# A change to a kernel

A Trainium2 kernel in Tile. Each change is traced through the code before it is run; then its result is given, and at the end why.

## The inputs

From the reference program:

~~~python
D_MODEL = 2048
BATCH = 1
SEQ = 512
DEPTH = 1
HEAD_DIM = 128
D_ATTN = D_MODEL // 2
N_ATTN_HEADS = D_ATTN // HEAD_DIM
D_GMLP = D_MODEL - D_ATTN
N_GMLP_HEADS = D_GMLP // HEAD_DIM
D_MIX = D_ATTN + D_GMLP
CHUNK = 128
Q_BLOCK = 128
D_FF = 4 * D_MODEL
D_IN_PROJ = 3 * D_ATTN + N_ATTN_HEADS + 2 * D_GMLP
EPS = 1e-6
kernel_name = "hymba_fox_gmlp_hybrid_block"
_first_inputs = setup_inputs
_narrow_inputs = setup_inputs
~~~

The reference program's inputs, by name, type and shape:

~~~text
x: float32 [1, 512, 2048]
norm_mix_g: float32 [1, 2048]
w_in: float32 [1, 2048, 5128]
b_f: float32 [1, 8]
gmlp_ln_g: float32 [1, 1024]
gmlp_ln_b: float32 [1, 1024]
w_s: float32 [1, 8, 128, 128]
b_s: float32 [1, 8, 128]
attn_out_g: float32 [1, 1024]
gmlp_out_g: float32 [1, 1024]
w_out: float32 [1, 2048, 2048]
norm_ffn_g: float32 [1, 2048]
w_ff1: float32 [1, 2048, 8192]
w_ff2: float32 [1, 8192, 2048]
norm_final_g: float32 [2048]
~~~

## The kernel

This version passes the check below. Parts that the changes do not touch are left out, as marked.

~~~python
import math
from contextlib import ExitStack
import concourse.bass as bass
from concourse import mybir
from concourse.masks import make_identity
from concourse._compat import with_exitstack
F32 = mybir.dt.float32
F32R = mybir.dt.float32r
BF16 = mybir.dt.bfloat16
AF = mybir.ActivationFunctionType
ALU = mybir.AluOpType
AX = mybir.AxisListType
PE = mybir.EngineType.PE
P = 128
D = 2048
S = 512
NT = S // P
KT = D // P
DA = 1024
H = 8
DFF = 8192
NU = DFF // 512
# ... lines 23 to 25 left out
MASKED = -1.0e30
G_MIX, G_OUT, G_FFN, B_S, B_F, G_LAST = 0, 16, 32, 48, 56, 57
AHEAD = 3
@with_exitstack
def hybrid_block(ctx, tc, xT, win, wf_in, wout, w1, w2, cols_in, ln_in, ws_in, out):
    nc = tc.nc
    const = ctx.enter_context(tc.tile_pool(name="const", bufs=1))
# ... lines 33 to 52 stand in the diff
        return ps_mm.tile([P, 512], F32, tag="mm", name=name)
    def ax(name, which=0):
        return ps_ax.tile([P, 512], F32, tag=f"ax{which}", name=name)
    def f(ap):
        return ap.bitcast(F32)
    warm = t2("warm").bitcast(BF16)[:, 0:512]
    nc.vector.memset(warm, 0.0)
    nc.scalar.copy(sm.tile([P, 1], F32, tag="rs", name="act_warm"), warm[:, 0:1])
# ... lines 61 to 66 left out
    one_col = const.tile([P, 1], F32, name="one_col")
    nc.gpsimd.memset(one_col, 1.0)
    mask = const.tile([P, P], F32, name="mask")
    nc.gpsimd.memset(mask, 0.0)
    nc.gpsimd.affine_select(out=mask, in_=mask, pattern=[[-1, P]], compare_op=ALU.is_ge,
                            fill=MASKED, base=0, channel_multiplier=1)
    cols = const.tile([P, 73], F32, name="cols")
# ... lines 74 to 81 stand in the diff
    def load_x(k, n, eng=None):
        (eng or nc.sync).dma_start(out=xr[k // 4][:, k % 4:k % 4 + n, :], in_=xT[k:k + n].rearrange("k p c -> p k c"))
    def split_x(k):
        t = xr[k // 4][:, k % 4, :]
        nc.scalar.copy(xh[k], t)
        nc.vector.tensor_tensor(xl[k], t, f(xh[k]), ALU.subtract)
    def square_x(k):
        t = xr[k // 4][:, k % 4, :]
        if k == 0:
            nc.scalar.activation(ss1, t, AF.Square)
        else:
            nc.scalar.activation(t, t, AF.Square)
            nc.gpsimd.tensor_tensor(ss1, ss1, t, ALU.add)
# ... lines 95 to 102 stand in the diff
        inv_root(r, pr[:, 0:NT], n, NT)
    def spread_parts(r, name):
        dg, dh, dl = t2(f"dg_{name}"), t2(f"dh_{name}", F32R), t2(f"dl_{name}", F32R)
        for tb in range(NT):
            nc.vector.tensor_scalar(dg[:, tb * P:(tb + 1) * P], ident, r[:, tb:tb + 1], None, ALU.mult)
        nc.scalar.copy(dh, dg)
        nc.vector.tensor_tensor(dl, dg, f(dh), ALU.subtract)
        return dh, dl
    def spread(dst, dh, dl, name):
        pb = ax(f"pb_{name}", 1)
# ... lines 113 to 115 left out
    def mm3(ps, ah, al, bh, bl, start, stop):
        nc.tensor.matmul(ps, lhsT=ah, rhs=bh, start=start, stop=False)
        nc.tensor.matmul(ps, lhsT=ah, rhs=bl, start=False, stop=False)
        nc.tensor.matmul(ps, lhsT=al, rhs=bh, start=False, stop=stop)
    def split_w(raw, gcol, name, pool, tags):
        wh = pool.tile([P, 512], F32R, tag=tags[0], name=f"wh_{name}")
        wl = pool.tile([P, 512], F32R, tag=tags[1], name=f"wl_{name}")
        if gcol is None:
            nc.scalar.copy(wh, raw)
            nc.vector.tensor_tensor(wl, raw, f(wh), ALU.subtract)
        else:
            g = cols[:, gcol:gcol + 1]
            nc.scalar.activation(wh, raw, AF.Copy, scale=g)
            nc.vector.scalar_tensor_tensor(wl, raw, g, f(wh), ALU.mult, ALU.subtract)
        return wh, wl
    def load_pair(src, name, parts=1):
        raw = raw_pool.tile([P, 2, 512], F32, tag="raw", name=f"raw_{name}")
        flat = raw.rearrange("p a b -> p (a b)")
        for i in range(parts):
            c = slice(i * 1024 // parts, (i + 1) * 1024 // parts)
            nc.sync.dma_start(out=flat[:, c], in_=src[:, c])
        return raw
    units = []
    def unit(name, src, piece, nk, gcol, act, feature_major, done, pre=None, split=None, post=None):
        units.append(dict(name=name, src=src, piece=piece, nk=nk, gcol=gcol, act=act,
                          feature_major=feature_major, done=done, pre=pre, split=split,
                          post=post))
    tasks = []
    def start_task(gen, wait=1):
        tasks.append([wait, gen])
    def tick():
        for t in list(tasks):
            t[0] -= 1
            if t[0] <= 0:
                try:
                    t[0] = next(t[1])
                except StopIteration:
                    tasks.remove(t)
    def run_units():
        steps = [(u, k) for u in units for k in range(u["nk"])]
        ready, raws = {}, {}
        def prepare(i):
            u, k = steps[i]
            if u["pre"]:
                u["pre"](k)
            if k % 2 == 0:
                raws[0] = load_pair(u["src"][u["piece"] + k // 2], f"{u['name']}_{k}", 2 if u["pre"] and i == 0 else 1)
            if u["split"]:
                u["split"](k)
            ready[i] = split_w(raws[0][:, k % 2, :], None if u["gcol"] is None else u["gcol"] + k,
                               f"{u['name']}_{k}", w_pool, ("wh", "wl"))
            if u["post"]:
                u["post"](k)
        n = 0
        for i, (u, k) in enumerate(steps):
# ... lines 171 to 175 left out
            wh, wl = ready.pop(i)
            ah, al = u["act"](k)
            for m in range(4):
                c = slice(m * P, (m + 1) * P)
                first, last = k == 0, k == u["nk"] - 1
# ... lines 181 to 188 left out
    def xact(k):
# ... lines 190 to 198 left out
    def v_done(half):
        def done(ps):
            vh, vl = s8(f"vh{half}", F32R), s8(f"vl{half}", F32R)
            for tb in range(NT):
                r = r1[:, tb:tb + 1]
                nc.scalar.activation(vh[:, tb, :], ps[tb], AF.Copy, scale=r)
                nc.vector.scalar_tensor_tensor(vl[:, tb, :], ps[tb], r, f(vh[:, tb, :]), ALU.mult, ALU.subtract)
            v_half[half] = (vh, vl)
            if half == 0:
                gates()
# ... lines 209 to 266 left out
    attn_h, attn_l = [None] * 2, [None] * 2
    def qk_done(u):
        def done(ps):
            qkh, qkl = s8(f"qkh{u}", F32R), s8(f"qkl{u}", F32R)
            for m in range(4):
                t = t2(f"qkt{u}_{m}")
                nc.vector.scalar_tensor_tensor(t, ps[m], 1.0 / math.sqrt(128.0) if m < 2 else 1.0, rB,
                                               ALU.mult, ALU.mult)
                nc.scalar.copy(qkh[:, m, :], t)
                nc.vector.tensor_tensor(qkl[:, m, :], t, f(qkh[:, m, :]), ALU.subtract)
            qk[u] = (qkh, qkl)
            heads.append(2 * u)
            heads.append(2 * u + 1)
# ... lines 280 to 288 left out
    def head_task(h):
# ... lines 290 to 297 left out
        nFk, nFm = t2(f"nFk{h}"), t2(f"nFm{h}")
        nc.scalar.copy(nFk, pB)
        nc.vector.tensor_tensor(nFm.rearrange("p (t c) -> p t c", c=P), pB.rearrange("p (t c) -> p t c", c=P),
                                mask.unsqueeze(1).broadcast_to([P, NT, P]), ALU.add)
        p = {}
        def scores(qb):
            n = (qb + 1) * P
            q = slice(qb * P, n)
            pS = ax(f"pS{h}_{qb}")
            mm3(pS[:, 0:n], qkh[:, i, q], qkl[:, i, q], qkh[:, 2 + i, 0:n], qkl[:, 2 + i, 0:n], True, True)
            p[qb] = t2(f"p{h}_{qb}")
            mx = sm.tile([P, 2], F32, tag="mx", name=f"mx{h}_{qb}")
            m = mx[:, 0:1]
            if qb:
                nc.vector.tensor_tensor_reduce(p[qb][:, 0:qb * P], pS[:, 0:qb * P], nFk[:, 0:qb * P], 1.0, -3.0e38,
                                               ALU.add, ALU.max, accum_out=m)
            nc.vector.tensor_tensor_reduce(p[qb][:, q], pS[:, q], nFm[:, q], 1.0, m if qb else -3.0e38,
                                           ALU.add, ALU.max, accum_out=mx[:, 1:2])
            nFc = nFq[:, qb, h:h + 1]
            nc.vector.tensor_scalar(m, mx[:, 1:2], nFc, None, ALU.subtract)
            nc.vector.tensor_scalar(m, m, -1.0, nFc, ALU.mult, ALU.subtract)
            rs = sm.tile([P, 1], F32, tag="rs", name=f"rs{h}_{qb}")
            nc.scalar.activation(p[qb][:, 0:n], p[qb][:, 0:n], AF.Exp, bias=m, accum_out=rs)
            nc.vector.reciprocal(rs, rs)
            nc.vector.tensor_scalar(p[qb][:, 0:n], p[qb][:, 0:n], rs, None, ALU.mult)
        def transposes(qb):
            q = slice(qb * P, (qb + 1) * P)
            pT = ax(f"pT{h}_{qb}", 1)
            for kb in range(qb + 1):
                nc.tensor.transpose(pT[:, kb * P:(kb + 1) * P], p[qb][:, kb * P:(kb + 1) * P], ident)
            pTv = pT.rearrange("p (k c) -> p k c", c=P)[:, 0:qb + 1, :]
            nc.scalar.copy(pth[:, 0:qb + 1, q], pTv)
            nc.vector.tensor_tensor(ptl[:, 0:qb + 1, q], pTv, f(pth[:, 0:qb + 1, q]), ALU.subtract)
        scores(0)
        yield 1
        scores(1)
# ... lines 334 to 340 stand in the diff
        transposes(1)
        yield 1
        transposes(2)
        yield 1
        transposes(3)
        yield 3
        vh, vl = v_half[h // 4]
        pO = ax(f"pO{h}", 1)
        for kb in range(NT):
            c = slice(kb * P, S)
            mm3(pO[:, c], vh[:, kb, hc], vl[:, kb, hc], pth[:, kb, c], ptl[:, kb, c], kb == 0, kb == NT - 1)
        if h % 4 == 0:
            attnT[h // 4] = s8(f"attnT{h // 4}")
        a = attnT[h // 4][:, h % 4, :]
        nc.scalar.copy(a, pO)
        if h == 0:
            attnT["ss"] = const.tile([P, 512], F32, tag="ssum", name="ssa")
            nc.gpsimd.tensor_tensor(attnT["ss"], a, a, ALU.mult)
        else:
            sq = t2(f"sqa{h}")
            nc.gpsimd.tensor_tensor(sq, a, a, ALU.mult)
            nc.gpsimd.tensor_tensor(attnT["ss"], attnT["ss"], sq, ALU.add)
        if h == H - 1:
            yield 3
            r = sm.tile([P, NT], F32, tag="rt", name="rt_attn")
            sum_inv_root(r, attnT["ss"], DA, "attn")
            parts = spread_parts(r, "attn")
            yield 5
# ... lines 369 to 375 stand in the diff
                yield 1
    def gelu_take(ps, dst):
        for tb in range(NT):
            nc.scalar.activation(dst[:, tb, :], ps[tb], AF.Copy, scale=r1[:, tb:tb + 1])
    def gelu_twice(z, name):
        w = t2(f"w{name}")
        nc.scalar.activation(w, z, AF.Square)
        nc.vector.scalar_tensor_tensor(w, w, 1.0 / GELU_B, z, ALU.add, ALU.mult)
        nc.scalar.activation(w, w, AF.Tanh, scale=GELU_C * GELU_B)
        nc.vector.scalar_tensor_tensor(z, w, 1.0, z, ALU.add, ALU.mult)
# ... lines 386 to 390 left out
    def spatial_weight(h):
        ws = sm.tile([P, P], F32, tag="sel", name=f"ws{h}", bufs=2)
        wsh = sm.tile([P, P], F32R, tag="wsh", name=f"wsh{h}", bufs=2)
        wsl = sm.tile([P, P], F32R, tag="wsl", name=f"wsl{h}", bufs=2)
# ... lines 395 to 397 left out
        nc.scalar.copy(wsh, ws)
        nc.vector.tensor_tensor(wsl, ws, f(wsh), ALU.subtract)
        gate_w[h] = wsh, wsl
    def zv_done(c):
        def done(ps):
            gv[c] = s8(f"gv{c}")
            gelu_take(ps, gv[c])
            start_task(zv_task(c))
        return done
    def zv_task(c):
        if c == 0:
            gate_w["ln"] = s8("ln")
            nc.scalar.dma_start(out=gate_w["ln"], in_=ln_in.broadcast_to([P, 4, 512]))
        for tb in range(NT):
            gelu_twice(gv[c][:, tb, :], f"zv{c}_{tb}")
            nc.vector.bn_stats(bn[:, tb, c, :], gv[c][:, tb, :])
            yield 1
# ... lines 415 to 420 left out
        yield 1
        for cc in range(2):
            gvh[cc], gvl[cc] = s8(f"gvh{cc}", F32R), s8(f"gvl{cc}", F32R)
            for tb in range(NT):
                g = gv[cc][:, tb, :]
                nc.vector.scalar_tensor_tensor(g, g, mv[:, tb, 0:1], ln[:, cc, :], ALU.subtract, ALU.mult)
                nc.vector.scalar_tensor_tensor(g, g, rstd[:, tb:tb + 1], ln[:, 2 + cc, :], ALU.mult, ALU.add)
                nc.scalar.copy(gvh[cc][:, tb, :], g)
                nc.vector.tensor_tensor(gvl[cc][:, tb, :], g, f(gvh[cc][:, tb, :]), ALU.subtract)
                yield 1
    ssg = const.tile([P, NT, 2], F32, name="ssg")
    rg = const.tile([P, NT], F32, name="rg")
    rG = const.tile([P, 512], F32, tag="rB", name="rG")
# ... lines 434 to 442 stand in the diff
            h = 4 * c + j
            hc = slice(j * P, (j + 1) * P)
            pm = ax(f"pm{h}").rearrange("p (t c) -> p t c", c=P)
            wsh, wsl = gate_w[h]
            mm3(pm, wsh, wsl, gvh[c][:, :, hc], gvl[c][:, :, hc], True, True)
            nc.vector.scalar_tensor_tensor(u[:, :, hc], pm, cols[:, B_S + h:B_S + h + 1], u[:, :, hc],
                                           ALU.add, ALU.mult)
        def turn(j):
            if j == 0:
                gm_h[c], gm_l[c] = s8(f"gh{c}", F32R), s8(f"gl{c}", F32R)
            pg = ax(f"pg{c}_{j}", 1 - j % 2)
            for tb in range(NT):
                nc.tensor.transpose(pg[:, tb * P:(tb + 1) * P], u[:, tb, j * P:(j + 1) * P], ident)
            nc.scalar.copy(gm_h[c][:, j, :], pg)
            nc.vector.tensor_tensor(gm_l[c][:, j, :], pg, f(gm_h[c][:, j, :]), ALU.subtract)
        for tb in range(NT):
            gelu_twice(u[:, tb, :], f"zu{c}_{tb}")
            spatial_weight(4 * c + tb) if tb < 2 else None
            yield 1
        yield 2
        mix(0)
        spatial_weight(4 * c + 2)
        yield 1
        mix(1)
        spatial_weight(4 * c + 3)
        yield 2
        mix(2)
        yield 1
# ... lines 471 to 474 left out
        yield 2
        turn(1)
        yield 1
        turn(2)
        for tb in range(NT):
            nc.scalar.activation(t2(f"sqg{c}_{tb}"), u[:, tb, :], AF.Square, accum_out=ssg[:, tb, c:c + 1])
        if c == 1:
            nc.vector.tensor_reduce(rg, ssg, axis=AX.X, op=ALU.add)
            inv_root(rg, rg, DA, NT, 4.0 * EPS)
            parts = spread_parts(rg, "gm")
        yield 1
        turn(3)
        if c == 1:
            yield 4
            spread(rG, *parts, "gm")
# ... lines 490 to 518 stand in the diff
                else:
# ... lines 520 to 525 stand in the diff
    r2 = const.tile([P, NT], F32, name="r2")
    x2d = [dram.tile([P, NT, 512], F32, name=f"x2d{c}") for c in range(4)]
# ... lines 528 to 534 stand in the diff
            nc.sync.dma_start(out=x2d[c][:, :, m * P:(m + 1) * P], in_=xt.rearrange("p (t c) -> p t c", c=P))
# ... lines 536 to 651 stand in the diff
        def prepare(i):
# ... lines 653 to 671 stand in the diff
        def add_ps(c, op=ALU.add):
            def how(t, ps):
# ... lines 674 to 697 stand in the diff
            a = acc[th, q]
            for t in range(2):
                tb = 2 * th + t
                nc.vector.scalar_tensor_tensor(a[:, t, :], a[:, t, :], r2[:, tb:tb + 1], x2l[:, t, :],
                                               ALU.mult, ALU.add)
                nc.scalar.activation(x2l[:, t, :], a[:, t, :], AF.Square, accum_out=sums[:, tb, q:q + 1])
        def finish(th):
            tbs = slice(2 * th, 2 * th + 2)
            r = rl[:, tbs]
            nc.vector.tensor_reduce(r, sums[:, tbs, :], axis=AX.X, op=ALU.add)
            inv_root(r, r, D, 2)
            for q in range(4):
                for t in range(2):
                    a, rt = acc[th, q][:, t, :], rl[:, 2 * th + t:2 * th + t + 1]
                    if t:
                        nc.scalar.activation(a, a, AF.Copy, scale=rt)
                    else:
# ... lines 715 to 721 stand in the diff
                        for t in range(2):
                            c = 2 * jj + j
                            nc.tensor.transpose(ps[:, j * 256 + t * P:j * 256 + (t + 1) * P],
                                                acc[th, q][:, t, c * P:(c + 1) * P], ident)
                    for j in range(2):
                        k = 4 * q + 2 * jj + j
                        g = cols[:, G_LAST + k:G_LAST + k + 1]
                        d = y[:, 2 * jj + j, :]
                        if j:
                            nc.vector.tensor_scalar(d, ps[:, 256:512], g, None, ALU.mult)
                        else:
                            nc.scalar.activation(d, ps[:, 0:256], AF.Copy, scale=g)
                nc.sync.dma_start(out=out[q * 512:(q + 1) * 512, th * 256:(th + 1) * 256].rearrange("(m p) c -> p m c", p=P),
                                  in_=y)
                if q == 1:
                    yield 1
        banks, kept = {}, {}
        def evacuate(x, p):
            kc, n = units2[x]
            first, end = kc == 0, kc == LAST
            o = order_of(x)
            name = f"{x}_{p}"
            lo, hi = 2 * n, 2 * n + 1
            X, Y, Z = banks["X"], banks.get("Y"), banks.get("Z")
            def done(c):
                if end:
                    settle(*c, x2_for[c])
            if p == P1:
                kept[1], how = keep(f"k1_{x}")
                take(X, how)
                if end:
                    for c in ((0, lo), (0, hi), (1, hi), (1, lo)):
                        x2_for[c] = load_x2(*c)
            elif p == P2:
                add_kept((0, lo), kept[1], first, Y, ALU.add, ALU.add)
                done((0, lo))
            elif p == P6:
                kept[2], how = keep(f"k2_{x}")
                take(X, how)
            elif p == P5:
                kept[5], how = keep(f"k5_{x}")
                take(Z, how)
            elif p == P7:
                add_kept((1, hi), kept[5], first, X, ALU.subtract, ALU.add)
                if o is final:
                    take(X, add_ps((1, lo)))
                done((1, hi))
            elif p == P3:
                add_kept((0, hi), kept[2], first, Z, ALU.add, ALU.subtract)
                done((0, hi))
                if o is final:
                    start_task(finish(0), 1)
            elif p == P4:
                b = banks["W"] if o is final else X
                if first:
                    take(b, lambda t, ps: nc.scalar.copy(acc[1, lo][:, t, :], ps))
                else:
                    take(b, add_ps((1, lo)))
# ... lines 780 to 791 stand in the diff
        n_ready = 3
        for i, (x, p, h) in enumerate(groups):
            while n_ready < len(groups) and n_ready <= i + 2:
# ... lines 795 to 804 stand in the diff
                chain, new = "W", True
            if h == 0 and new:
                banks[chain] = [mm(f"b{chain}{x}_{t}") for t in range(2)]
            wh, wl = ready.pop(i)
            a = facs[kc, p]
            for j in range(2):
                for t in range(2):
                    c = slice(j * 256 + t * P, j * 256 + (t + 1) * P)
                    ah, al = a[:, h, c], a[:, h, 512 + j * 256 + t * P:512 + j * 256 + (t + 1) * P]
                    bh, bl = wh[:, j * 512:(j + 1) * 512], wl[:, j * 512:(j + 1) * 512]
                    start, stop = new and h == 0 and j == 0, h == 1 and j == 1
                    for w, (l, r) in enumerate(((ah, bh), (ah, bl), (al, bh))):
                        nc.tensor.matmul(banks[chain][t], lhsT=l, rhs=r, start=start and w == 0,
                                         stop=stop and w == 2, skip_group_check=True)
            if h == 1:
                evacuate(x, p)
                if n == 1:
                    load_factor(kc + 1, p)
            tick()
        while tasks:
            tick()
    def first_load(k):
# ... lines 827 to 829 left out
        elif k % 2 == 0:
            load_x(k, 2)
    def first_post(k):
# ... lines 833 to 837 left out
        if k == KT - 1:
            start_task(norm1_task(), AHEAD)
    def in_unit(i, name, feature_major, done, *hooks):
        unit(name, win, 8 * i, KT, G_MIX, xact, feature_major, done, *hooks)
# ... lines 842 to 848 left out
    in_unit(7, "zv1", False, zv_done(1))
    in_unit(8, "zu0", False, zu_done(0))
    in_unit(9, "zu1", False, zu_done(1))
    def a_unit(c):
        unit(f"oa{c}", wout, 8 * c, 8, G_OUT,
             lambda k: (attn_h[k // 4][:, k % 4, :], attn_l[k // 4][:, k % 4, :]), True, a_done(c))
# ... lines 855 to 876 stand in the diff
    return w.reshape(k // 256, 2, P, c // 512, 512).transpose(3, 0, 2, 1, 4).reshape(-1, P, 1024)
def kernel(**inputs):
    import numpy as _np
    import concourse.bacc as _bacc
    import concourse.tile as _tile
    from concourse import mybir as _mybir
# ... lines 883 to 893 left out
    forget = _np.zeros((1, P), a["b_f"].dtype)
    forget[0, 0:H] = forget[0, 32:32 + H] = a["b_f"][0]
    laid = {
        "xT": a["x"][0].T.reshape(KT, P, S),
        "win": _pieces(_np, _np.concatenate(order, axis=1)),
        "wf": w_in[:, 3 * DA:z0].reshape(KT, P, H).transpose(1, 0, 2),
        "wout": _pieces(_np, a["w_out"][0]),
        "w1": _pieces(_np, a["w_ff1"][0]),
        "w2": a["w_ff2"][0].reshape(NU, 2, 2, P, 4, 512).transpose(0, 4, 1, 3, 2, 5).reshape(-1, P, 1024),
        "cols": _np.concatenate([_np.concatenate(columns).reshape(56, P), forget, a["norm_final_g"].reshape(KT, P)]).T,
# ... lines 904 to 908 left out
    for name, v in laid.items():
        v = _np.ascontiguousarray(v)
        arrays[f"in_{name}_dram"] = v
        args.append(nc.dram_tensor(f"in_{name}_dram", v.shape, _mybir.dt.from_np(v.dtype), kind="ExternalInput").ap())
# ... lines 913 to 917 left out
~~~

## The check

Each version is built for the chip and then run in the instruction-level simulator with its race detector on. The run must end, and the outputs must be finite and agree with the reference within bounds. A version can fail by a data race, a semaphore race, a deadlock, NaN or inf, wrong values, a read of memory that it has not written, or a refusal by the build. The simulator fills memory that was never written with NaN and refuses most reads of bytes that still belong to an earlier tile. Tile gives a tile its slot at its first write; tiles of one tag take their slots in the order in which the code first writes them, while other ready work may be reordered; a deadlock over slots is found when the kernel is built.

## Change 1, to the kernel above

~~~diff
--- before.py
+++ after.py
@@ -33,20 +33,20 @@
     sm = ctx.enter_context(tc.tile_pool(name="sm", bufs=4))
     raw_pool = ctx.enter_context(tc.tile_pool(name="raw_pool", bufs=4))
     dram = ctx.enter_context(tc.tile_pool(name="dram", bufs=1, space=bass.MemoryType.DRAM))
-    early = ExitStack()
-    def early_pool(name, bufs):
-        return early.enter_context(tc.tile_pool(name=name, bufs=bufs, side="right", reuse_waits="tile"))
-    b_pool = ctx.enter_context(tc.tile_pool(name="b_pool", bufs=1))
-    xs_stack = ExitStack()
-    w_pool = xs_stack.enter_context(tc.tile_pool(name="w_pool", bufs=4, reuse_waits="tile"))
-    xs_pool = xs_stack.enter_context(tc.tile_pool(name="xs_pool", bufs=32, reuse_waits="tile"))
-    s8_pool = early_pool("s8_pool", 10)
-    t2_pool = early_pool("t2_pool", 7)
+    left_stack, right_stack = ExitStack(), ExitStack()
+    def pool(name, bufs, side, stack=ctx):
+        return stack.enter_context(tc.tile_pool(name=name, bufs=bufs, side=side, reuse_waits="tile"))
+    w_pool = pool("w_pool", 4, "left")
+    sl_pool = pool("sl_pool", 8, "left", left_stack)
+    sx_pool = pool("sx_pool", 2, "right")
+    b_pool = pool("b_pool", 1, "right", right_stack)
+    t2_pool = pool("t2_pool", 7, "right", right_stack)
+    sr_pool = pool("sr_pool", 8, "right", right_stack)
     ps_mm = ctx.enter_context(tc.tile_pool(name="ps_mm", bufs=6, space=bass.MemoryType.PSUM))
     ps_ax = ctx.enter_context(tc.tile_pool(name="ps_ax", bufs=1, space=bass.MemoryType.PSUM))
     ctx.enter_context(tc.manual_schedule(engines={PE}))
-    def s8(name, dtype=F32):
-        return s8_pool.tile([P, 4, 512], dtype, tag="s8", name=name)
+    def s8(name, dtype=F32, where=None):
+        return (where or sr_pool).tile([P, 4, 512], dtype, tag="s8", name=name)
     def t2(name, dtype=F32):
         return t2_pool.tile([P, 512], dtype, tag="t2", name=name)
     def mm(name):
@@ -74,8 +74,8 @@
     pwarm = ax("pwarm")
     for _ in range(12):
         nc.tensor.matmul(pwarm, lhsT=warm[:, 0:P], rhs=warm, start=True, stop=True)
-    xh = [xs_pool.tile([P, 512], F32R, tag="xs", name=f"xh{k}") for k in range(KT)]
-    xl = [xs_pool.tile([P, 512], F32R, tag="xs", name=f"xl{k}") for k in range(KT)]
+    xh4, xl4 = ([s8(f"{n}{c}", F32R, sl_pool) for c in range(4)] for n in ("xh", "xl"))
+    xh, xl = ([x4[k // 4][:, k % 4, :] for k in range(KT)] for x4 in (xh4, xl4))
     ss1 = const.tile([P, 512], F32, tag="ssum", name="ss1")
     xr = [s8(f"xr{c}") for c in range(4)]
     nc.scalar.dma_start(out=cols, in_=cols_in)
@@ -95,8 +95,8 @@
     def inv_root(dst, src, n, m, eps=EPS):
         nc.vector.tensor_scalar(dst, src, 1.0 / n, eps, ALU.mult, ALU.add)
         nc.gpsimd.tensor_tensor(dst, dst, neg_half[:, 0:1].broadcast_to([P, m]), ALU.pow)
-    def sum_inv_root(r, ss, n, name):
-        pr = ax(f"pr_{name}", 1)
+    def sum_inv_root(r, ss, n, name, bank=None):
+        pr = bank or ax(f"pr_{name}", 1)
         for tb in range(NT):
             nc.tensor.matmul(pr[:, tb:tb + 1], lhsT=ss[:, tb * P:(tb + 1) * P], rhs=one_col,
                              start=True, stop=True)
@@ -334,7 +334,7 @@
         yield 1
         scores(2)
         yield 1
-        pth, ptl = s8(f"pth{h}", F32R), s8(f"ptl{h}", F32R)
+        pth, ptl = s8(f"pth{h}", F32R, sx_pool), s8(f"ptl{h}", F32R, sx_pool)
         transposes(0)
         scores(3)
         yield 1
@@ -369,7 +369,7 @@
             spread(rA, *parts, "attn")
     def attn_split_task():
         for c in range(2):
-            attn_h[c], attn_l[c] = s8(f"ah{c}", F32R), s8(f"al{c}", F32R)
+            attn_h[c], attn_l[c] = (s8(f"{n}{c}", F32R, sl_pool if c else None) for n in ("ah", "al"))
             for j in range(4):
                 nc.scalar.copy(attn_h[c][:, j, :], attnT[c][:, j, :])
                 nc.vector.tensor_tensor(attn_l[c][:, j, :], attnT[c][:, j, :], f(attn_h[c][:, j, :]), ALU.subtract)
@@ -434,9 +434,11 @@
     gm_h, gm_l = [None] * 2, [None] * 2
     def zu_done(c):
         def done(ps):
-            u = s8(f"u{c}")
+            u = s8(f"u{c}", F32, sx_pool)
             gelu_take(ps, u)
             start_task(mix_task(c, u))
+            if c == 1:
+                start_task(load_x4())
         return done
     def mix_task(c, u):
         def mix(j):
@@ -490,29 +492,36 @@
     oa = {}
     ffn = {}
     part = {}
+    x4 = {}
+    def load_x4():
+        for c in range(4):
+            x4[c] = s8(f"x4_{c}", F32, sl_pool)
+            for i in range(2):
+                nc.sync.dma_start(out=x4[c][:, 2 * i:2 * i + 2, :],
+                                  in_=xT[4 * c + 2 * i:4 * c + 2 * i + 2].rearrange("k p c -> p k c"))
+                yield 3
     def a_done(c):
         def done(ps):
             if c != 2:
-                oa[c] = s8(f"oa{c}")
+                oa[c] = s8(f"oa{c}", F32, sx_pool if c < 2 else sl_pool)
             for m in range(4):
                 k = 4 * c + m
                 o = part[k] = t2(f"part{k}") if c == 2 else oa[c][:, m, :]
                 nc.vector.tensor_tensor(o, ps[m], rA, ALU.mult)
-                nc.gpsimd.tensor_tensor(o, o, f(xh[k]), ALU.add)
-                nc.gpsimd.tensor_tensor(o, o, f(xl[k]), ALU.add)
+                nc.gpsimd.tensor_tensor(o, o, x4[c][:, m, :], ALU.add)
         return done
     def g_done(c):
         def done(ps):
+            if c == 3:
+                stage["first"] = first_product()
+                next(stage["first"])
             if c == 2:
                 oa[c] = s8(f"oa{c}")
             for m in range(4):
                 k = 4 * c + m
                 o, t = oa[c][:, m, :], t2(f"x2_{k}")
-                g = cols[:, G_FFN + k:G_FFN + k + 1]
                 nc.vector.tensor_tensor(t, ps[m], rG, ALU.mult)
                 nc.vector.tensor_tensor(o, part[k], t, ALU.add)
-                nc.scalar.activation(xh[k], o, AF.Copy, scale=g)
-                nc.vector.scalar_tensor_tensor(xl[k], o, g, f(xh[k]), ALU.mult, ALU.subtract)
                 if k == 0:
                     ffn["ss"] = const.tile([P, 512], F32, tag="ssum", name="ssf")
                     nc.scalar.activation(ffn["ss"], o, AF.Square)
@@ -520,6 +529,14 @@
                     nc.scalar.activation(t, o, AF.Square)
                     nc.gpsimd.tensor_tensor(ffn["ss"], ffn["ss"], t, ALU.add)
             start_task(turn_x2(c), 6)
+            scale_x2(c)
+            if c < 2:
+                make_forms(c, range(NF))
+            elif c == 2:
+                make_forms(c, (A11, A12))
+            else:
+                make_forms(2, (S1, S2, S3, S4, A22))
+                make_forms(3, (A11, A12, S1, S2, S3, S4, A22))
             if c == 3:
                 start_task(norm2_task(), 6)
         return done
@@ -528,7 +545,7 @@
     def turn_x2(c):
         for m in range(4):
             xt = t2(f"x2t{c}_{m}")
-            pt = ax(f"px{c}_{m}", m % 2)
+            pt = mm(f"px{c}_{m}") if c == 3 else ax(f"px{c}_{m}", m % 2)
             for tb in range(NT):
                 nc.tensor.transpose(pt[:, tb * P:(tb + 1) * P], oa[c][:, m, tb * P:(tb + 1) * P], ident)
             nc.scalar.copy(xt, pt)
@@ -536,116 +553,199 @@
             yield 2
     def norm2_task():
         r = sm.tile([P, NT], F32, tag="rt", name="rt_ffn")
-        sum_inv_root(r, ffn["ss"], D, "ffn")
+        sum_inv_root(r, ffn["ss"], D, "ffn", mm("pr_ffn"))
         nc.vector.tensor_tensor(r2, r, r, ALU.mult)
         yield 1
     NF = 7
     A11, A12, A22, S1, S2, S3, S4 = range(NF)
+    P1, P2, P3, P4, P5, P6, P7 = range(1, 8)
+    left = {P1: A11, P2: A12, P3: S4, P4: A22, P5: S1, P6: S2, P7: S3}
+    usual = (P1, P2, P5, P6, P7, P3, P4)
     fac = [dram.tile([NF, P, 1024], F32, name=f"fac{u}") for u in range(NU)]
-    t1d = [dram.tile([2, P, 1024], F32, name=f"t1d{u}") for u in range(NU)]
-    t3d = [dram.tile([2, P, 1024], F32, name=f"t3d{u}") for u in range(NU)]
+    stage = {}
     here = tc.keep_in_program_order
+    def pairs(t):
+        return t.rearrange("p (q c) -> p q c", q=2)
+    t1d = [dram.tile([4, P, 512], F32, name=f"t1d{u}") for u in range(NU)]
+    t3d = [dram.tile([4, P, 512], F32, name=f"t3d{u}") for u in range(NU)]
+    def w1_block(u, j, c, n):
+        return w1[8 * u + 2 * j:8 * u + 2 * j + 2][:, :, c:c + n].rearrange("q p c -> p q c")
     def sums_task():
         for u in range(NU):
-            for n in range(2):
-                for e in range(2):
-                    c = slice(512 * e, 512 * (e + 1))
-                    b11, b12, b22 = (b_pool.tile([P, 512], F32, tag=f"b{i}", name=f"b{u}{n}{e}{i}") for i in range(3))
-                    for b, i in ((b12, 2), (b11, 0), (b22, 3)):
-                        here(nc.sync.dma_start(out=b, in_=w2[8 * u + 4 * n + i][:, c]))
-                    yield 2
-                    here(nc.vector.tensor_tensor(b11, b11, b12, ALU.add))
-                    here(nc.vector.tensor_tensor(b22, b22, b12, ALU.add))
-                    yield 2
-                    here(nc.sync.dma_start(out=t1d[u][n][:, c], in_=b11))
-                    here(nc.sync.dma_start(out=t3d[u][n][:, c], in_=b22))
-                    yield 3
-    mid = {}
-    late = ExitStack()
-    def open_mid():
-        early.close()
-        def pool(name, bufs, stack=ctx):
-            return stack.enter_context(tc.tile_pool(name=name, bufs=bufs, side="right", reuse_waits="tile"))
-        mid["f_lo"] = pool("f_lo", 1)
-        mid["w2"] = pool("w2_pool", 3)
-        mid["stage"] = pool("stage", 1, late)
-    def s8m(name, tag, dtype=F32, bufs=1):
-        return mid["stage"].tile([P, 4, 512], dtype, tag=tag, name=name, bufs=bufs)
-    def f1_done(u):
-        def done(ps):
-            if u == 0:
-                open_mid()
-            if u == NU - 1:
-                xs_stack.close()
-                mid["second"] = second_product()
-                next(mid["second"])
-            sq = s8m(f"sq{u}", "sq")
-            for m in range(4):
-                nc.scalar.activation(sq[:, m, :], ps[m], AF.Relu)
-                nc.scalar.activation(sq[:, m, :], sq[:, m, :], AF.Square)
-            start_task(factors_task(u, sq))
-        return done
-    def factors_task(u, sq):
-        def v(t):
-            return t.rearrange("p (j c) -> p j c", j=2)
-        a11, a21 = sq[:, 0:2, 0:256], sq[:, 0:2, 256:512]
-        a12, a22 = sq[:, 2:4, 0:256], sq[:, 2:4, 256:512]
-        s = s8m(f"s{u}", "s")
-        s1, s2, s3, s4 = (v(s[:, i, :]) for i in range(4))
-        form = [a11, a12, a22, s1, s2, s3, s4]
+            for j in range(4):
+                b11, b12, b22 = (b_pool.tile([P, 512], F32, tag=f"b{i}", name=f"b{u}{j}{i}") for i in range(3))
+                for b, c in ((b12, 256), (b11, 0), (b22, 768)):
+                    here(nc.sync.dma_start(out=pairs(b), in_=w1_block(u, j, c, 256)))
+                yield 2
+                here(nc.vector.tensor_tensor(b11, b11, b12, ALU.add))
+                here(nc.vector.tensor_tensor(b22, b22, b12, ALU.add))
+                yield 1
+                here(nc.sync.dma_start(out=t1d[u][j], in_=b11))
+                here(nc.sync.dma_start(out=t3d[u][j], in_=b22))
+                yield 2
+    forms, x2g = {}, {}
+    def scale_x2(c):
+        xg, sx = s8(f"xg{c}", F32, sx_pool), s8(f"sx{c}", F32, sx_pool)
+        for m in range(4):
+            k = 4 * c + m
+            nc.scalar.activation(xg[:, m, :], oa[c][:, m, :], AF.Copy, scale=cols[:, G_FFN + k:G_FFN + k + 1])
+        xv = xg.rearrange("p (i r) c -> p r i c", r=2)
+        a11, a12, a21, a22 = (xv[:, r, :, t:t + 256] for t in (0, 256) for r in range(2))
+        s1, s2, s3, s4 = (pairs(sx[:, i, :]) for i in range(4))
+        nc.vector.tensor_tensor(s1, a21, a22, ALU.subtract)
+        nc.vector.tensor_tensor(s2, s1, a11, ALU.subtract)
+        nc.vector.tensor_tensor(s3, a11, a21, ALU.subtract)
+        nc.vector.tensor_tensor(s4, a12, s2, ALU.add)
+        x2g[c] = [a11, a12, a22, s1, s2, s3, s4]
+    def make_forms(c, which):
+        for i in which:
+            if c % 2 == 0:
+                forms[i, c // 2] = (sr_pool if c // 2 else sl_pool).tile([P, 4, 2, 256], F32R, tag="s8", name=f"form{i}_{c}")
+            t = forms[i, c // 2][:, 2 * (c % 2):2 * (c % 2) + 2]
+            nc.scalar.copy(t[:, :, 0, :], x2g[c][i])
+            nc.vector.tensor_tensor(t[:, :, 1, :], x2g[c][i], f(t[:, :, 0, :]), ALU.subtract)
+    def first_product():
+        groups = [(u, j, p) for u in range(NU) for j in range(4) for p in usual]
+        blocks, ready, banks = {}, {}, {}
+        def load(u, j):
+            if u >= NU:
+                return
+            b11, t1, t3 = (pairs(t2(f"{n}_{u}{j}")) for n in ("b11", "t1", "t3"))
+            r = raw_pool.tile([P, 2, 512], F32, tag="raw", name=f"r{u}{j}")
+            nc.sync.dma_start(out=b11, in_=w1_block(u, j, 0, 256))
+            nc.sync.dma_start(out=r, in_=w1_block(u, j, 512, 512))
+            nc.sync.dma_start(out=t1, in_=pairs(t1d[u][j]))
+            nc.sync.dma_start(out=t3, in_=pairs(t3d[u][j]))
+            blocks[u, j] = {P1: b11, P2: r[:, :, 0:256], P3: r[:, :, 256:512], P4: t1, P5: t1, P6: t1, P7: t3}
+        def prepare(i):
+            u, j, p = groups[i]
+            b = blocks[u, j]
+            if p == P6:
+                nc.vector.tensor_tensor(b[P6], b[P6], b[P3], ALU.add)
+            if p == P4:
+                nc.vector.tensor_tensor(b[P4], b[P4], b[P2], ALU.add)
+            wh = w_pool.tile([P, 512], F32R, tag="wh", name=f"fh{u}{j}_{p}")
+            wl = w_pool.tile([P, 512], F32R, tag="wl", name=f"fl{u}{j}_{p}")
+            nc.scalar.copy(pairs(wh), b[p])
+            nc.vector.tensor_tensor(pairs(wl), b[p], pairs(f(wh)), ALU.subtract)
+            ready[i] = wh, wl
+            if p == P4:
+                load(*divmod(4 * u + j + 2, 4))
+        sq = {}
+        def square(t):
+            nc.scalar.activation(t, t, AF.Relu)
+            nc.scalar.activation(t, t, AF.Square)
+        def evacuate(u, p):
+            ps = banks[p]
+            if p == P1:
+                sq["a"], sq["b"] = s8(f"sqa{u}_", F32, sx_pool), s8(f"sqb{u}_", F32, sx_pool)
+            a0, a1, a2, a3 = (sq["a"][:, i, :] for i in range(4))
+            b0, b1, b2, b3 = (sq["b"][:, i, :] for i in range(4))
+            add = nc.vector.tensor_tensor
+            if p == P1:
+                nc.scalar.copy(a0, ps)
+            elif p == P2:
+                add(a1, a0, ps, ALU.add)
+                square(a1)
+            elif p == P5:
+                nc.scalar.copy(a2, ps)
+            elif p == P6:
+                add(a3, a0, ps, ALU.add)
+            elif p == P7:
+                add(b0, a3, ps, ALU.add)
+                add(b1, a2, b0, ALU.subtract)
+                square(b1)
+            elif p == P3:
+                add(b2, a2, ps, ALU.add)
+                add(b2, b2, a3, ALU.subtract)
+                square(b2)
+            else:
+                add(b0, b0, ps, ALU.add)
+                square(b0)
+                start_task(factors_task(u, [a1, b2, b1, a0, a3, a2, b3], b0))
+        load(0, 0)
+        load(0, 1)
+        for i in range(3):
+            prepare(i)
+        yield
+        n_ready = 3
+        for i, (u, j, p) in enumerate(groups):
+            while n_ready < len(groups) and n_ready <= i + 3:
+                prepare(n_ready)
+                n_ready += 1
+            if j == 0:
+                banks[p] = ax(f"q{u}_{p}", 0 if p == P3 else 1) if p in (P3, P4) else mm(f"q{u}_{p}")
+            if i == len(groups) - 1:
+                stage["second"] = second_product()
+            wh, wl = ready.pop(i)
+            a = forms[left[p], j // 2]
+            for q in range(2):
+                ah, al = a[:, 2 * (j % 2) + q, 0, :], a[:, 2 * (j % 2) + q, 1, :]
+                for m in range(2):
+                    c = slice(q * 256 + m * P, q * 256 + (m + 1) * P)
+                    d = banks[p][:, m * 256:(m + 1) * 256]
+                    for w, (l, r) in enumerate(((wh, ah), (wl, ah), (wh, al))):
+                        nc.tensor.matmul(d, lhsT=l[:, c], rhs=r, start=j == 0 and q == 0 and m == 0 and w == 0,
+                                         stop=j == 3 and q == 1 and w == 2, skip_group_check=True)
+            if i == len(groups) - 1:
+                next(stage["second"])
+            if j == 3:
+                evacuate(u, p)
+            if i % 2:
+                tick()
+    def factors_task(u, form, a21):
+        a11, a12, a22, s1, s2, s3, s4 = form
         def put(i):
-            t = mid["stage"].tile([P, 2, 512], F32R, tag="fc", name=f"fc{u}_{i}", bufs=3)
-            h, l = v(t[:, 0, :]), v(t[:, 1, :])
-            nc.scalar.copy(h, form[i])
-            nc.vector.tensor_tensor(l, form[i], f(h), ALU.subtract)
+            t = raw_pool.tile([P, 2, 512], F32R, tag="raw", name=f"fc{u}_{i}")
+            nc.scalar.copy(t[:, 0, :], form[i])
+            nc.vector.tensor_tensor(t[:, 1, :], form[i], f(t[:, 0, :]), ALU.subtract)
             nc.sync.dma_start(out=fac[u][i], in_=f(t).rearrange("p a c -> p (a c)"))
-        nc.gpsimd.tensor_tensor(s1, a21, a22, ALU.subtract)
-        nc.gpsimd.tensor_tensor(s3, a11, a21, ALU.subtract)
+        yield 1
+        nc.vector.tensor_tensor(s1, a21, a22, ALU.subtract)
+        nc.vector.tensor_tensor(s3, a11, a21, ALU.subtract)
         for i in (A11, A12):
+            put(i)
             yield 1
+        nc.vector.tensor_tensor(s2, s1, a11, ALU.subtract)
+        nc.vector.tensor_tensor(s4, a12, s2, ALU.add)
+        for i in (A22, S1, S3, S2, S4):
             put(i)
-        nc.gpsimd.tensor_tensor(s2, s1, a11, ALU.subtract)
-        nc.gpsimd.tensor_tensor(s4, a12, s2, ALU.add)
-        for i in (A22, S1, S3, S2, S4):
             yield 1
-            put(i)
     def second_product():
-        def pool(name, bufs):
-            return ctx.enter_context(tc.tile_pool(name=name, bufs=bufs, reuse_waits="tile"))
-        acc_pool = pool("acc_pool", 1)
-        s_pool = pool("s_pool", 3)
-        f_hi = pool("f_hi", 1)
-        raw2 = pool("raw2", 5)
-        f_lo, w2_pool = mid["f_lo"], mid["w2"]
+        left_stack.close()
+        right_stack.close()
+        w2_pool = pool("w2_pool", 3, "left")
+        f_lo = pool("f_lo", 1, "left")
+        raw2a = pool("raw2a", 2, "left")
+        acc_pool = pool("acc_pool", 1, "right")
+        f_hi = pool("f_hi", 1, "right")
+        raw2b = pool("raw2b", 2, "right")
+        y_pool = pool("y_pool", 5, "right")
         acc = {(th, q): acc_pool.tile([P, 2, 512], F32, name=f"acc{th}{q}") for th in range(2) for q in range(4)}
         NK = NU // 2
         LAST = NK - 1
-        P1, P2, P3, P4, P5, P6, P7 = range(1, 8)
-        left = {P1: A11, P2: A12, P3: S4, P4: A22, P5: S1, P6: S2, P7: S3}
-        usual = (P1, P2, P5, P6, P7, P3, P4)
         final = (P1, P2, P5, P6, P3, P7, P4)
         units2 = [(kc, n) for kc in range(NK) for n in range(2)]
         def order_of(x):
             return final if units2[x] == (LAST, 1) else usual
         groups = [(x, p, h) for x in range(len(units2)) for p in order_of(x) for h in range(2)]
         raws, facs, ready = {}, {}, {}
-        B11, B21, B22, T1, T3 = range(5)
-        source = {P1: B11, P2: B21, P3: B22, P4: T1, P5: T1, P6: T1, P7: T3}
-        follows = {P1: (0, T3), P6: (1, B11), P7: (1, B21), P3: (1, T1), P4: (1, B22)}
+        B11, B12, B21, B22 = range(4)
+        source = {P1: B11, P2: B21, P3: B22, P4: B21, P5: B11, P6: B11, P7: B12}
+        follows = {P6: B11, P7: B12, P3: B22, P4: B21}
         def load(x, b, h):
             if x >= len(units2):
                 return
             kc, n = units2[x]
-            u = 2 * kc + h
-            t = (raw2 if b in (T1, B22) else raw_pool).tile([P, 2, 512], F32, tag="raw", name=f"raw{x}_{b}_{h}")
-            piece = {B11: w2[u * 8 + 4 * n], B21: w2[u * 8 + 4 * n + 1], B22: w2[u * 8 + 4 * n + 3],
-                     T1: t1d[u][n], T3: t3d[u][n]}[b]
+            row, col = divmod(b, 2)
+            where = {B21: raw2a, B22: raw2b}.get(b, raw_pool)
+            t = where.tile([P, 2, 512], F32, tag="raw", name=f"raw{x}_{b}_{h}")
             raws[x, b, h] = t.rearrange("p a b -> p (a b)")
-            nc.sync.dma_start(out=raws[x, b, h], in_=piece)
+            nc.sync.dma_start(out=raws[x, b, h], in_=w2[((2 * kc + h) * 4 + 2 * n + col) * 2 + row])
         def load_factor(kc, p):
             if kc >= NK:
                 return
-            t = (f_hi if p in (P3, P4) else f_lo).tile([P, 2, 1024], F32R, tag=f"fac{p}", name=f"fac{kc}_{p}")
+            t = (f_hi if p in (P7, P3, P4) else f_lo).tile([P, 2, 1024], F32R, tag=f"fac{p}", name=f"fac{kc}_{p}")
             for h in range(2):
                 nc.sync.dma_start(out=f(t)[:, h, :], in_=fac[2 * kc + h][left[p]])
             facs[kc, p] = t
@@ -653,19 +753,22 @@
             x, p, h = groups[i]
             def raw(b):
                 return raws[x, b, h]
+            if p == P5:
+                nc.vector.tensor_tensor(raw(B11), raw(B11), raw(B12), ALU.add)
             if p == P6:
-                nc.vector.tensor_tensor(raw(T1), raw(T1), raw(B22), ALU.add)
+                nc.vector.tensor_tensor(raw(B11), raw(B11), raw(B22), ALU.add)
+            if p == P7:
+                nc.vector.tensor_tensor(raw(B12), raw(B12), raw(B22), ALU.add)
             s = raw(source[p])
             wh = w2_pool.tile([P, 1024], F32R, tag="wh", name=f"wh{x}_{p}_{h}")
             wl = w2_pool.tile([P, 1024], F32R, tag="wl", name=f"wl{x}_{p}_{h}")
             nc.scalar.copy(wh, s)
             nc.vector.tensor_tensor(wl, s, f(wh), ALU.subtract)
             if p == P6:
-                nc.vector.tensor_tensor(raw(T1), raw(T1), raw(B21), ALU.add)
+                nc.vector.tensor_tensor(raw(B21), raw(B21), raw(B11), ALU.add)
             ready[i] = wh, wl
             if p in follows:
-                ahead, b = follows[p]
-                load(x + ahead, b, h)
+                load(x + 1, follows[p], h)
         def take(bank, how):
             for t in range(2):
                 how(t, bank[t])
@@ -674,24 +777,24 @@
                 nc.vector.tensor_tensor(acc[c][:, t, :], acc[c][:, t, :], ps, op)
             return how
         def keep(name):
-            s = s_pool.tile([P, 2, 512], F32, tag="s", name=name)
+            s = [w_pool.tile([P, 512], F32, tag=tag, name=f"{name}_{tag}") for tag in ("wh", "wl")]
             def how(t, ps):
-                nc.scalar.copy(s[:, t, :], ps)
+                nc.scalar.copy(s[t], ps)
             return s, how
         def add_kept(c, s, first, bank, ps_op, s_op):
-            if first:
-                for t in range(2):
-                    if ps_op is ALU.subtract:
-                        nc.vector.tensor_tensor(acc[c][:, t, :], s[:, t, :], bank[t], ALU.subtract)
-                    else:
-                        nc.vector.tensor_tensor(acc[c][:, t, :], bank[t], s[:, t, :], s_op)
-            else:
-                take(bank, add_ps(c, ps_op))
-                nc.vector.tensor_tensor(acc[c], acc[c], s, s_op)
+            for t in range(2):
+                a = acc[c][:, t, :]
+                if not first:
+                    nc.vector.tensor_tensor(a, a, bank[t], ps_op)
+                    nc.vector.tensor_tensor(a, a, s[t], s_op)
+                elif ps_op is ALU.subtract:
+                    nc.vector.tensor_tensor(a, s[t], bank[t], ALU.subtract)
+                else:
+                    nc.vector.tensor_tensor(a, bank[t], s[t], s_op)
         sums = const.tile([P, NT, 4], F32, name="sums")
         rl = const.tile([P, NT], F32, name="rl")
         def load_x2(th, q):
-            t = late_pool["y"].tile([P, 2, 512], F32, tag="y", name=f"x2l{th}{q}")
+            t = y_pool.tile([P, 2, 512], F32, tag="y", name=f"x2l{th}{q}")
             nc.sync.dma_start(out=t, in_=x2d[q][:, 2 * th:2 * th + 2, :])
             return t
         def settle(th, q, x2l):
@@ -715,7 +818,7 @@
                         nc.vector.tensor_scalar(a, a, rt, None, ALU.mult)
             yield 3
             for q in range(4):
-                y = late_pool["y"].tile([P, 4, 256], F32, tag="y", name=f"y{th}{q}")
+                y = y_pool.tile([P, 4, 256], F32, tag="y", name=f"y{th}{q}")
                 for jj in range(2):
                     ps = mm(f"pt{th}{q}{jj}")
                     for j in range(2):
@@ -780,12 +883,13 @@
                 done((1, lo))
                 if o is final:
                     start_task(finish(1), 1)
-        x2_for, late_pool = {}, {}
-        for p in usual:
+        x2_for = {}
+        for p, b in ((P1, B11), (P2, B21), (P5, B12), (P6, B22)):
             load_factor(0, p)
-            if p in (P1, P2, P5, P6):
-                for h in range(2):
-                    load(0, {P1: B11, P2: B21, P5: T1, P6: B22}[p], h)
+            for h in range(2):
+                load(0, b, h)
+        for p in (P7, P3, P4):
+            load_factor(0, p)
         for i in range(3):
             prepare(i)
         yield
@@ -795,10 +899,6 @@
                 prepare(n_ready)
                 n_ready += 1
             kc, n = units2[x]
-            if x == 2 and not late_pool:
-                assert not tasks, tasks
-                late.close()
-                late_pool["y"] = ctx.enter_context(tc.tile_pool(name="y_pool", bufs=7, side="right", reuse_waits="tile"))
             chain = {P1: "X", P6: "X", P7: "X", P4: "X", P2: "Y", P5: "Z", P3: "Z"}[p]
             new = p in (P1, P2, P5)
             if p == P4 and order_of(x) is final:
@@ -855,22 +955,16 @@
     def g_unit(c):
         unit(f"og{c}", wout, 8 * c + 4, 8, G_OUT + 8,
              lambda k: (gm_h[k // 4][:, k % 4, :], gm_l[k // 4][:, k % 4, :]), True, g_done(c))
-    a_unit(0)
-    a_unit(1)
-    g_unit(0)
-    g_unit(1)
-    a_unit(2)
-    a_unit(3)
-    g_unit(2)
-    g_unit(3)
-    def f1_unit(u):
-        unit(f"f{u}", w1, 8 * u, KT, None, xact, True, f1_done(u))
-    for u in range(NU):
-        f1_unit(u)
+    for c in range(4):
+        a_unit(c)
+    for c in range(4):
+        g_unit(c)
     start_task(attention_task())
     start_task(sums_task(), 18)
     run_units()
-    for _ in mid["second"]:
+    for _ in stage["first"]:
+        pass
+    for _ in stage["second"]:
         pass
 def _pieces(np, w):
     k, c = w.shape
~~~

### Trace

1. The diff, in order.
   - Pools: `xs_pool` (32 x 2 KiB) and `s8_pool` (10 x 8 KiB) become `sl_pool` (8 slots, left), `sx_pool` (2 slots, right) and `sr_pool` (8 slots, right). `s8` gains `where`; its tag is always "s8".
   - `xh`, `xl`: views of eight `sl_pool` tiles.
   - `sum_inv_root`: optional `bank`.
   - `pth`, `ptl`: to `sx_pool`. `ah1`, `al1`: to `sl_pool`.
   - `zu_done`: `u` in `sx_pool`, and `load_x4` is started.
   - `a_done`: `oa0`, `oa1` in `sx_pool`, `oa3` in `sl_pool`; adds `x4` in place of `xh` and `xl`.
   - `g_done`: starts the first product, calls `scale_x2` and `make_forms`.
   - `turn_x2`, `norm2_task`: use `mm` banks in places.
   - `sums_task`: now sums w1 blocks.
   - `first_product`, `factors_task`: seven products per unit, with squares in `sx_pool` and factors in `raw_pool`.
   - `second_product`: closes both stacks and opens new pools; sums over w2 are formed on chip; `keep` uses `w_pool`.
   - Units: `a_unit` 0..3, then `g_unit` 0..3; both products are drained at the end.

2. Space. Old first phase: `w_pool` 16 KiB + `xs_pool` 64 + `s8_pool` 80 + `t2_pool` 14 + `b_pool` 6 = 180 KiB. New: 16 + 64 + 16 + 6 + 14 + 64 = 180 KiB, identical.
   Second phase, left: `w2_pool` 3 x 2 x 4 = 24, `f_lo` 4 x 8 = 32, `raw2a` 8, total 64 KiB, equal to the closed `sl_pool`. Right: `acc` 32, `f_hi` 3 x 8 = 24, `raw2b` 8, `y_pool` 20, total 84 KiB, equal to 6 + 14 + 64 closed. Space closes.

3. w1 indexing. One piece holds two k-tiles of 512 columns. `w1_block(u, j, 0, 256)` is the even k-tile, first half; 256 is its second half; 512 and 768 are the odd tile's halves. So b11, b12, b21, b22 are at 0, 256, 512, 768. `sums_task` reads 256, 0 and 768, and forms b11+b12 and b22+b12. `load` reads `r` at 512, width 512, giving P2 = b21 and P3 = b22. P6 adds b22 to t1, and P4 adds b21 afterwards. These agree with the usage of `left`.

4. `x4` names. `start_task(load_x4())` runs at zu1's end. With one tick per step, `x4[0]` is set at tick 1, `x4[3]` near tick 19, with its second half near 22. `a_done(0)` comes after 8 steps and `a_done(3)` after 32. The tick line of `run_units` is left out, but at that rate each name exists before its read.

5. `sl_pool` slots after the input units. Tiles: `x4_0..3`, `ah1`, `al1`, `oa3`: seven of eight. At `g_done(0)`, seven `form{i}_0` tiles are wanted. `x4` (4) and `ah1`, `al1` (2) are finished after unit oa3, and one slot was free: 4 + 2 + 1 = 7, beside `oa3`. This fits.

6. `sr_pool` late. `oa2` plus seven `form{i}_2` is eight. At `g_done(2)`, `gh0`, `gl0`, `gh1`, `gl1`, `oa2` and forms A11, A12 make seven. The other five come once the `gm` tiles are read by unit og3. This fits.

7. `sx_pool` has two slots. First writes in code order: `pth0`, `ptl0` ... `pth7`, `ptl7`, `u0`, `u1`, `oa0`, `oa1`, `xg0`, `sx0`, `xg1`, `sx1`, and so on. Up to `u1` there is turnover: a head's pair is last read by its `pO` product. `oa0` takes the slot that `u0` or `u1` frees after `mix_task`, and `oa1` the other.
   Question: when does `oa0` end? It is written in `a_done(0)`:
   `oa[c] = s8(f"oa{c}", F32, sx_pool if c < 2 else sl_pool)`.
   All four `a_unit`s run before the first `g_unit`, so `oa0` and `oa1` are both live when `g_done(0)` runs. There `o = oa[c][:, m, :]` is rewritten in place, and `scale_x2(0)` follows.

8. `scale_x2(0)` does `xg, sx = s8(f"xg{c}", F32, sx_pool), s8(f"sx{c}", F32, sx_pool)`, then
   `nc.scalar.activation(xg[:, m, :], oa[c][:, m, :], AF.Copy, ...)`.
   The first write of `xg0` needs an `sx_pool` slot; both belong to `oa0` and `oa1`.
   - `oa0` is released only after all its accessors, and four of them are these very activations into `xg0`, which cannot start without the slot.
   - `oa1` is released only after `g_done(1)` and `scale_x2(1)`, whose reads of `oa1` write `xg1`. `xg1` is first written after `xg0` and `sx0` in the same tag, so it also waits on `xg0`.
   Each possible source of a slot for `xg0` is behind `xg0` itself.

9. Could reordering free it? Only `PE` is under `manual_schedule`; other ready work may move. Moving `turn_x2(0)` earlier releases nothing, because the `xg0` activation still reads `oa0`. The order of first writes within the tag is fixed. Could another pool serve? `where or sr_pool` selects `sx_pool` here, and no printed line closes `sx_pool`, which lives on `ctx`. The cycle holds on every schedule.

10. A similar place, `g_done(3)`: `scale_x2(3)` is written before `make_forms(2, (S1, S2, S3, S4, A22))`, while `xg2` and `sx2` fill the two slots. Those forms write into `sr_pool`, not `sx_pool`, and may be scheduled before `xg3`'s write, so `xg2` and `sx2` can be released. This one is not a cycle, unlike step 8, where the blocked write itself is the needed reader.

11. Remaining places, briefly. `t2_pool`: six tiles for `load(0, 0)` and `load(0, 1)` leave one of seven for the `x2_` and `x2t` tiles, which come and go singly. PSUM: the first product keeps P1, P2, P5, P6, P7 in `mm` and P3, P4 in the two `ax` tags; each [P,512] F32 is one 2 KiB bank. The start flag is set only at j, q, m, w all 0, so the second m half finds its bits clear and overwrites, as the Trainium skill's PSUM page states for one `first_mm` per bank and quadrant with disjoint columns. VectorE reads one PSUM input at most in `evacuate`. No GpSimd instruction added touches PSUM: `a_done` adds `o` and `x4`, both SBUF.

12. Weighing. The slot cycle of steps 7 to 9 is certain: three tiles, `oa0`, `oa1` and `xg0`, must be live together in a pool of two. It is met while the kernel is built, before any value could be computed. Nothing found earlier would refuse the trace. The forecast is a deadlock over the slots of `sx_pool`.

Verdict before the run: it deadlocks (chance of passing: 4 in 100).

### Result

The version deadlocked.

~~~text
DeadlockException: Deadlock detected!
Tile b911_5682 (needed by I-5684, InstDMACopy from kernel.py::578) is waiting for a slot of tag 'b1' of pool 'b_pool' (bufs=1); all of that tag's slots are held by b901_5533.
Tile xg0_5592 (needed by I-5594, InstActivation from kernel.py::591) is waiting for a slot of tag 's8' of pool 'sx_pool' (bufs=2); all of that tag's slots are held by oa0_4836, oa1_5067.
Tile r10_6688 (needed by I-6690, InstDMACopy from kernel.py::616) is waiting for a slot of tag 'raw' of pool 'raw_pool' (bufs=4); all of that tag's slots are held by r00_6241, r01_6249, r02_6395, r03_6554.
Tile fh00_7_6343 (needed by I-6345, InstTensorCopy from kernel.py::629) is waiting for a slot of tag 'wh' of pool 'w_pool' (bufs=4); all of that tag's slots are held by fh00_1_6254, fh00_2_6258, fh00_5_6262, fh00_6_6326.
If the tiles on a line above must be live at the same time, raise bufs= for their tag or give some of them another tag.
  line 1008, in kernel: with _tile.TileContext(nc) as tc:
~~~

## Trying a fix

Steps 7 to 9 found it: xg0_5592 (I-5594, InstActivation) is the xg0 whose slot both oa0_4836 and oa1_5067 hold in sx_pool (bufs=2). The repair must house those two elsewhere until their readers finish; sr_pool has the room, and sx_pool stays with xg/sx.

~~~diff
--- before.py
+++ after.py
@@ -504,5 +504,5 @@
         def done(ps):
             if c != 2:
-                oa[c] = s8(f"oa{c}", F32, sx_pool if c < 2 else sl_pool)
+                oa[c] = s8(f"oa{c}", F32, sl_pool if c == 3 else sr_pool)
             for m in range(4):
                 k = 4 * c + m
~~~

In sr_pool, ah0, al0, four gm tiles, oa0 and oa1 make exactly eight. Around g_done(2), oa0 has been turned, so four gm tiles, oa1, oa2 and two forms again make eight; after og3, oa2 and seven forms remain. Pool sizes are unchanged. The b_pool, raw_pool and w_pool lines are likely consequences. The risk is an unprinted tile living longer, or the ax banks meeting turn_x2(2) as the first product begins, since the tick line is left out. Chance of passing: 68 in 100.

The patched version passed the check.

The run confirms that moving `oa0` and `oa1` to `sr_pool` cures the fault for the check; the patched version was not run on a chip. The repair parted `xg0` and `sx0` from `oa0` and `oa1`; that it must be `oa0` and `oa1` that move, as the try put it, was a choice. It adds no ordering instruction, and gives up only the placement of those two tiles in `sx_pool` and spare room in `sr_pool`. The forecast's first count of eight leaned on left-out mix and attention lines. The pass fits its reading of the other message lines as consequences, without proving each link.

## Why change 1 failed

The rule that decides the case has two parts. First writes within a tag follow the order of the code, as the setting of the check says; and a tile is released only after all its accessors, which is Tile's own rule. A first write that reads a tile holding the needed slot therefore cannot free that slot.

Before the change `g_done` wrote its scaled halves into `xh[k]` and `xl[k]`, tiles of `xs_pool` that existed already, so reading `oa[c]` there asked for no new slot of its tag.

On a chip. The build stops while the instructions are being ordered, so no program exists and nothing reaches a chip.

The trace in hindsight. Steps 7 and 8 decided it, and step 9 rightly closed the ways out. The recounts agree: 180 KiB before and after, 64 and 84 KiB in the second phase, `x4[3]` named at tick 19, five forms left for `g_done(3)`.

Step 4 rested on the left-out tick line of `run_units`. The patched version keeps the pool sizes, indexing and names that steps 2 to 5 and 11 examined, and it passes with `oa0` and `oa1` added to the `sr_pool` that step 6 counted, so their doubts close for the simulator. Step 10's suspicion about `xg3`, which it closed, is also settled: `xg2`, `sx2`, `xg3` and `sx3` still share `sx_pool` in the patched version.

To carry over. When tiles move to a pool with few slots, or the order of units changes, list which tiles of that tag are live at each new first write. Check especially whether the instruction that makes that write is itself a reader of a tile holding a slot.
